# A change to a kernel

A Trainium2 kernel in Tile. Each change is traced through the code before it is run; then its result is given, and at the end why.

## The inputs

From the reference program:

~~~python
D_MODEL = 1024
BATCH = 1
SEQ = 512
DEPTH = 1
N_MEM = 256
D_FF = 2816
NORM_EPS = 1e-6
NEG_INF = -1e30
FORCE_SCORE = 1e4
NSA_HEADS = 8
NSA_GROUPS = 2
NSA_HPG = NSA_HEADS // NSA_GROUPS
NSA_HEAD_DIM = 64
CMP_BLOCK = 32
CMP_STRIDE = 16
CMP_HIDDEN = 256
SEL_BLOCK = 64
SEL_TOPK = 16
WINDOW = 512
WIN_QBLOCK = 128
SEL_QCHUNK = 16
REL_BUCKETS = 32
REL_MAX_DIST = 128
DN_HEADS = 4
DN_HEAD_DIM = 128
DN_CONV = 4
DN_CHUNK = 64
X_HEADS = 4
X_HEAD_DIM = 128
N_BRANCH = 3
NSA_Q = NSA_HEADS * NSA_HEAD_DIM
NSA_KV = NSA_GROUPS * NSA_HEAD_DIM
DN_W = DN_HEADS * DN_HEAD_DIM
X_W = X_HEADS * X_HEAD_DIM
IN_SPLITS = (NSA_Q, 6 * NSA_KV, 3 * NSA_HEADS, 3 * DN_W, DN_HEADS, DN_HEADS, DN_W, X_W)
IN_WIDTH = NSA_Q + 6 * NSA_KV + 3 * NSA_HEADS + 3 * DN_W + 2 * DN_HEADS + DN_W + X_W
kernel_name = "hybrid_nsa_deltanet_memory_macaron_block"
~~~

The reference program's inputs, by name, type and shape:

~~~text
x: float32 [1, 512, 1024]
mem: float32 [1, 256, 1024]
ffn1_pre_norm: float32 [1, 1024]
ffn1_w_gate: float32 [1, 1024, 2816]
ffn1_w_up: float32 [1, 1024, 2816]
ffn1_w_down: float32 [1, 2816, 1024]
ffn1_post_norm: float32 [1, 1024]
mix_pre_norm: float32 [1, 1024]
w_in: float32 [1, 1024, 3872]
cmp_pos_k: float32 [1, 32, 64]
cmp_pos_v: float32 [1, 32, 64]
cmp_k_w1: float32 [1, 2048, 256]
cmp_k_w2: float32 [1, 256, 64]
cmp_v_w1: float32 [1, 2048, 256]
cmp_v_w2: float32 [1, 256, 64]
rel_bias: float32 [32, 8]
dn_conv_w: float32 [1, 4, 1536]
dn_a_log: float32 [1, 4]
dn_dt_bias: float32 [1, 4]
dn_out_norm: float32 [1, 128]
mem_norm: float32 [1, 1024]
w_mem_kv: float32 [1, 1024, 1024]
w_branch_nsa: float32 [1, 512, 1024]
w_branch_dn: float32 [1, 512, 1024]
w_branch_mem: float32 [1, 512, 1024]
w_branch_gate: float32 [1, 1024, 3072]
w_out: float32 [1, 1024, 1024]
mix_post_norm: float32 [1, 1024]
ffn2_pre_norm: float32 [1, 1024]
ffn2_w_gate: float32 [1, 1024, 2816]
ffn2_w_up: float32 [1, 1024, 2816]
ffn2_w_down: float32 [1, 2816, 1024]
ffn2_post_norm: float32 [1, 1024]
~~~

## The kernel

This version passes the check below. Parts that the changes do not touch are left out, as marked.

~~~python
import contextlib
import math
import numpy as np
import concourse.bass as bass
import concourse.tile as tile
from concourse import mybir
from concourse._compat import with_exitstack
F32 = mybir.dt.float32
F32R = mybir.dt.float32r
BF16 = mybir.dt.bfloat16
I32 = mybir.dt.int32
AF = mybir.ActivationFunctionType
OP = mybir.AluOpType
AX = mybir.AxisListType
P = 128
D = 1024
KT = 8
TB = 4
SEQ = 512
NMEM = 256
DFF = 2816
FT = DFF // P
NH = 8
EPS = 1e-6
NEG = -1e30
RL, NJ = 640, 63
RC = RL + 16 * NJ
# ... lines 28 to 34 stand in the diff
        pool = lambda name, **k: ctx.enter_context(tc.tile_pool(name=name, **k))
        self.sp = pool("sp", bufs=2)
        self.cp = pool("cp", bufs=1)
        self.ring, self.ringi = None, 0
        self.nload, self.pool_every = 0, 0
        self.tp = pool("tp", bufs=2)
# ... lines 41 to 50 left out
        pw = self.bank("o", "warm")
        for _ in range(PRM.get("warm", 10)):
# ... lines 53 to 55 left out
        x = self.load_x(a["x"], tbs=(0, 1), c=slice(0, 512))
# ... lines 57 to 60 left out
        self.x0 = x
# ... lines 62 to 66 left out
    def mm(self, name="pmm"):
        return self.bank("mm", name)
    def bank4(self, i):
        return [self.bank(t, "acc_" + t) for t in (("mm", "mm", "o", "r"), ("e", "e", "s", "s"))[i]]
# ... lines 71 to 99 left out
        self.mmark = t.matmul(out, lh, rl, start=False, stop=last)
# ... lines 101 to 107 left out
        v.tensor_scalar(m, ss, float(scale), float(eps), op0=OP.mult, op1=OP.add)
# ... lines 109 to 118 left out
    RK = -0.5 * 0.375**3
# ... lines 120 to 122 left out
        v.tensor_scalar(m, s1, float(scale), s0, op0=OP.mult, op1=OP.add)
# ... lines 124 to 145 left out
    def norm(self, xs, tbs, spread=False, junk=()):
        nc = self.nc
        n = len(tbs)
        ss = self.sp.tile([P, n], F32, tag=f"ss{n}", name="ss")
# ... lines 150 to 159 left out
    def transp(self, xs, which, hi, lo, tbs, tags=("e",), ks=range(KT), full=None):
        nc = self.nc
        n = len(tbs)
        t = slice(tbs[0] * P, tbs[0] * P + n * P)
        for k0 in ks[::2]:
            pts = self.bank(tags[k0 // 2 % len(tags)], "ptr").rearrange("p (j t) -> p j t", j=2)
            for j in range(2):
                for i, b in enumerate(tbs):
                    nc.tensor.transpose(pts[:, j, i * P : (i + 1) * P], xs[b][:, (k0 + j) * P : (k0 + j + 1) * P], self.ident)
            for j in range(2):
                k, pt = k0 + j, pts[:, j]
                g = self.gpre[:, which, k : k + 1]
                i1 = nc.scalar.activation(hi[:, k, t], pt, AF.Copy, scale=g)
                i2 = nc.vector.scalar_tensor_tensor(lo[:, k, t], pt, g, hi[:, k, t].bitcast(F32), op0=OP.mult, op1=OP.subtract)
                if full:
                    nc.scalar.activation(full(k), pt, AF.Copy, scale=g)
        return i1, i2
    def normT(self, xs, which, hi, lo, tbs, tags=("e",)):
        self.norm(xs, tbs)
        self.transp(xs, which, hi, lo, tbs, tags)
# ... lines 180 to 186 left out
    def rowscale(self, xs, tbs, RB, engs, tag, after=None):
        nc = self.nc
        n = len(tbs)
        ss = self.sp.tile([P, n], F32, tag=f"ss{n}", name="ss")
# ... lines 191 to 211 left out
    def post_gain(self, gname, f, gb):
        self.nc.sync.dma_start(gb.rearrange("p h d -> p (h d)"), self.a[gname].partition_broadcast(P))
        if f != 1.0:
            self.nc.vector.tensor_scalar(gb, gb, float(f), None, op0=OP.mult)
        return gb
    def postnorm(self, acc, x, gb, sc, tbs, store, tmp, pre=None, s2=None, early=False):
        nc = self.nc
        n = len(tbs)
        pre = pre or {}
        if s2 is None:
            s2 = self.sp.tile([P, 2, n], F32, tag="s2", name="s2")
            self.sumsq(acc[0], s2, 0, n)
        else:
            s2 = s2[:, :, tbs[0] % s2.shape[2] :][:, :, :n]
        def gain(h):
            for i in range(n):
                if (h, i) not in pre:
                    t = pre[h, i] = tmp()
                    nc.vector.tensor_tensor(t, acc[h][i], gb[:, h], op=OP.mult)
        if early:
            gain(0)
        self.sumsq(acc[1], s2, 1, n)
        if early:
            gain(1)
        ss = self.sp.tile([P, n], F32, tag="ssp", name="ssp")
        nc.vector.tensor_tensor(ss, s2[:, 0], s2[:, 1], op=OP.add)
        r = self.rsqrt(ss, n, sc * sc / D, EPS, "rp")
        if sc != 1.0:
            nc.vector.tensor_scalar(r, r, float(sc), None, op0=OP.mult)
        gain(0)
        gain(1)
        for i, b in enumerate(tbs):
            for h in range(2):
                c = slice(h * 512, h * 512 + 512)
                nc.vector.scalar_tensor_tensor(x[b][:, c], pre[h, i], r[:, i : i + 1], x[b][:, c], op0=OP.mult, op1=OP.add)
            nc.sync.dma_start(store[b * P : (b + 1) * P], x[b])
    def ffn_tile(self, n, f, t, xh, xl, RB, H, banks=None, tags=("mm", "mm"), pre=None):
# ... lines 249 to 261 left out
            (nc.vector if w <= PRM["sgv"] else nc.gpsimd).tensor_tensor(sg[:, :r], sg[:, :r], RB, op=OP.mult)
# ... lines 263 to 265 left out
    S_A11, S_A12, S_A22, S_S3, S_S1, S_S4, S_S2 = range(7)
# ... lines 267 to 270 left out
    def fast_tokens(self, xh, xl, RB, room):
        nc, v = self.nc, self.nc.vector
        T4 = [P, 4, 256]
        b11, b21, b22, t1, t2, t3, t4, b12 = f = [room[:, 2 * i : 2 * i + 2].rearrange("p a (b t) -> p (a b) t", t=256) for i in range(8)]
# ... lines 275 to 289 left out
        def step(k, after=None):
            if k < 2:
                first = quarter((b11, b21)[k], k)
            elif k == 4:
                first = v.tensor_tensor(t1, b11, b12, op=OP.subtract)
                v.tensor_tensor(t3, b12, b22, op=OP.subtract)
            elif k == 5:
                first = v.scalar_tensor_tensor(t2, t1, -1.0, b22, op0=OP.mult, op1=OP.subtract)
                v.tensor_tensor(t4, t2, b21, op=OP.add)
            else:
                first = split(*((0, 5), (4, 1, 3), (6, 2))[k - 6])
            if after is not None:
                self.order(first, after)
        return step, full
    def fast_room(self, st):
        quads = [st.tile([P, 4, 512], F32, name=f"fq{i}") for i in range(2)]
        self.fr = quads, st.tile([P, 2, 512], F32, name="fs"), [st.tile([P, 256], F32, name=f"s7{i}") for i in range(2)]
# ... lines 307 to 310 left out
        self.sets = [self.fast_set([s])]
# ... lines 312 to 314 left out
    def hidden_parts(self, x1, n):
        dw = x1.enter_context(self.tc.tile_pool(name=f"dw{n}", bufs=1))
        new = lambda n, w, nm: dw.tile([P, n, w], F32R, name=nm)
        gb = dw.tile([P, 2, 512], F32, name="gb")
        lor = new(3, 512, "lor")
        l1 = new(FT // 2, 256, "Hl1")
        dw.tile([P, 7 * 256], F32, name="gap")
        self.wx = x1.enter_context(self.tc.tile_pool(name=f"wy{n}", bufs=1))
        self.own = 3
        new = lambda n, w, nm, d=x1.enter_context(self.tc.tile_pool(name=f"dv{n}", bufs=1)): d.tile([P, n, w], F32R, name=nm)
        hh, l0 = new(FT, 256, "Hh"), new(FT // 2, 256, "Hl0")
        return hh, [x[:, k] for x in (l0, l1) for k in range(FT // 2)], [lor[:, i] for i in range(3)], gb
    def fast_load(self, g, u, S, X):
# ... lines 328 to 341 left out
        for i, (x, c) in enumerate(((s, slice(3, 5)), (q[:, 2:], slice(5, 7)))):
# ... lines 343 to 345 left out
    def fast_tile(self, f, S, T, banks, s7, H, side=()):
        g, up = self.fast_prods(S, T, banks, s7, side=side)
        sg = self.tp.tile([P, SEQ], F32, tag="tmpa", bufs=2, name="sg")
        self.nc.scalar.activation(sg, g, AF.Silu)
        self.nc.vector.tensor_tensor(H[:, f], sg, up, op=OP.mult)
    def fast_prods(self, S, T, banks, s7, mid=(), side=()):
        nc, v, te = self.nc, self.nc.vector, self.nc.tensor
        hi, lo = S
        a, q7, g, u = banks
        a, q7, u = a[:, :256], q7[:, :256], u[:, :256]
        def prod(out, w, t, start=False):
            th, tl = T[t]
            for k in range(4):
                c = slice(k * P, k * P + P)
                wh, wl = hi[:, w, c], lo[:, w, c]
                m = lambda x, y, **kw: te.matmul(out, x, y, skip_group_check=True, **kw)
# ... lines 362 to 368 stand in the diff
        prod(q7, self.S_S3, self.T_T3, True)
        for f in mid[:1]:
            f()
        prod(a, self.S_S2, self.T_T2)
        nc.scalar.activation(u, a, AF.Copy, scale=-1.0)
        prod(g[:, :256], self.S_A12, self.T_B21)
        nc.scalar.copy(s7, q7)
        prod(a, self.S_S1, self.T_T1)
        nc.scalar.copy(g[:, 256:], a)
        prod(u, self.S_A22, self.T_T4)
# ... lines 379 to 381 left out
        v.tensor_tensor(up[:, 256:], s7, a, op=OP.subtract)
        v.tensor_tensor(up[:, :256], u, s7, op=OP.add)
        prod(g[:, 256:], self.S_S4, self.T_B22)
        return g, up
    def fast_phase(self, n, f0, xh, xl, RB, H, step, side=()):
        quads, sums, s7 = self.fr
        gu = lambda f: (self.a[f"ffn{n}_g"][f], self.a[f"ffn{n}_u"][f])
        banks = [[self.bank(t, "s" + t) for t in ("mm", "r" if i else "o", "e", "s")] for i in range(2)]
        for i in range(2):
            last = self.ffn_tile(n, f0 + i, slice(0, SEQ), xh, xl, RB, H, banks[i][2:])
            if not i:
                step(8, last)
        self.fast_load(*gu(f0 + 2), self.sets[0], (quads[0], sums))
        self.sets.append(self.fast_set([self.cp.tile([P, KT * SEQ], F32R, tag=g, name="f" + g) for g in ("xth", "xtl")]))
        self.fast_load(*gu(f0 + 3), self.sets[1], (quads[1], sums))
# ... lines 397 to 403 stand in the diff
        if p is None:
            p = self.mm("pfm")[:, : t.stop - t.start]
        n = 4 * len(ws)
        for k in range(n):
            wh, wl = ws[k // 4]
            c = slice((k % 4) * P, (k % 4) * P + P)
            self.mm3(p, wh[:, c], wl[:, c], xh[:, k, t], xl[:, k, t], k == 0, k == n - 1)
        return p
    def hsplit(self, H, Hh, Hl, k, t):
        return self.split(Hh[:, k], Hl[k], H[:, k, t])
    def down_half(self, Hh, Hl, wname, kts, tbs, acc, h, lor=(), step=None, t0=0):
        lag = len(lor) and len(lor) + 1
        ws = {}
        def mm(i, k):
            t = slice(tbs[i] * P - t0, tbs[i] * P - t0 + P)
            self.mm3(acc[i], Hh[:, k, t], Hl[k][:, t], *ws[k], k == 0, k == kts - 1)
        for k in range(kts):
            lo = lor[k - kts + lag - 1] if k > kts - lag else None
            ws[k] = self.wload(self.a[wname][h, k], lo=lo)
            if step:
                step(k)
            for i in range(1 if k >= kts - lag else len(tbs)):
                mm(i, k)
        for i in range(1, len(tbs)):
            for k in range(kts - lag, kts):
                mm(i, k)
    def weight_sums(self, w, n, cuts=4):
        g = self.nc.gpsimd
        nh = self.a[w].shape[1] // 2
        T = [self.dr.tile([nh, P, 512], F32, name=f"T{n}{i}") for i in range(4)]
# ... lines 434 to 444 stand in the diff
        pool = lambda name: x1.enter_context(self.tc.tile_pool(name=f"{name}{n}", bufs=1))
        dw = pool("dw")
        gb = dw.tile([P, 2, 512], F32, name="gb")
        self.sraw = [dw.tile([P, 4, 256], F32, name=f"sraw{i}") for i in range(2)]
        self.q7 = dw.tile([P, 2, 512], F32, name="q7")
        self.c2 = dw.tile([P, 2, 2, 512], F32, name="c2")
        lor = [dw.tile([P, 2, 512], F32R, name=f"lor{i}") for i in range(lors)]
        self.wx = None
        if lors < 4:
            self.wx = pool("wy")
            self.own = 6
        dv = pool("dv")
        ch = lambda nm: dv.tile([P, 4, 256], F32R, name=nm)
        sh2, sh3, sl2, sl3 = (ch(x) for x in ("sh2", "sh3", "sl2", "sl3"))
        if lors == 4:
            dv.tile([P, 128], F32, name="gap")
        dv = pool("dz")
        sl0, sl1, sh0, sh1 = (ch(x) for x in ("sl0", "sl1", "sh0", "sh1"))
        self.sring = [sh0, sh1, sh2, sh3], [sl0, sl1, sl2, sl3]
        return gb, lor
    def down7_banks(self):
        b4, c4 = self.bank8()
        return b4[:2], c4[:2], c4[2:], b4[2:]
    def down7_ring(self, los):
        rings = [self.cp.tile([P, KT, SEQ], t, tag=g, name=n) for t, g, n in ((F32, "xth", "ringr"), (F32R, "xtl", "ringh"))]
        two = lambda x: [x[:, i : i + 2] for i in range(0, x.shape[1], 2)]
        self.wring = two(rings[0]), two(rings[1]), los
    def down7(self, H, w, T, banks, done, ringed, lor=()):
# ... lines 473 to 475 left out
        sraw, q7, c2 = self.sraw, self.q7, self.c2
# ... lines 477 to 479 left out
        tt, st = v.tensor_tensor, v.scalar_tensor_tensor
        def s3(k, n):
# ... lines 482 to 484 left out
        def s2(k, n):
# ... lines 486 to 489 left out
        def s4(k, n):
# ... lines 491 to 527 left out
        for m, (acc, src, make, start, end, lag) in enumerate(seq):
# ... lines 529 to 536 left out
            def mm(i, k):
# ... lines 538 to 544 left out
            for g, ks in enumerate(groups):
                for k in ks:
                    if k in cuts:
# ... lines 548 to 552 left out
                        last = tt(low, f, hi.bitcast(F32), op=OP.subtract)
                        ops.update({k + i: (hi[:, i], low[:, i]) for i in range(n)})
                ws.update(weights(m, src, ks, lo.pop() if g >= hold and lo else None))
                for i in range(1 if g >= hold else 2):
                    for k in ks:
                        mm(i, k)
            if end and lag:
                end(0)
            for ks in groups[hold:]:
                for k in ks:
                    mm(1, k)
            for i in range(1 if lag else 0, 2) if end else ():
                end(i)
            done(m)
    def load_x(self, src, x=None, after=None, tbs=range(TB), c=slice(0, D)):
        if x is None:
            ts = [self.tp.tile([P, 2, D], F32, tag=t, name=t, bufs=1) for t in ("xa", "xb")]
            x = [ts[b // 2][:, b % 2] for b in range(TB)]
        for b in tbs:
            i = self.nc.sync.dma_start(x[b][:, c], src[b * P : (b + 1) * P, c])
            if after is not None:
                self.order(i, after)
        return x
    def order(self, later, earlier, how=mybir.DependencyClass.NoSync):
        d = mybir.DependencyInfo(how, mybir.DependencyReason.DATA)
        self.tc.add_manual_dep(getattr(later, "ins", later), getattr(earlier, "ins", earlier).name, d, reason="order")
# ... lines 579 to 592 stand in the diff
        self.mem_out(p, d[0][:, h * NMEM : (h + 1) * NMEM])
    def mem_out(self, p, d):
        t = self.tp.tile([P, 512], F32, tag="tmpb", name="mkv", bufs=2)[:, : p.shape[1]]
        self.nc.scalar.copy(t, p)
        self.nc.sync.dma_start(d, t)
    def mem_v(self, mh, ml, d):
        pv = [self.mm("pmv0"), self.mm("pmv1")]
        for k in range(KT):
            wh, wl = self.wload(self.a["mem_v"][0, k])
            for b in range(2):
                t = slice(b * P, b * P + P)
                self.mm3(pv[b], mh[:, k, t], ml[:, k, t], wh, wl, k == 0, k == KT - 1)
        for b in range(2):
            self.mem_out(pv[b], d[1][:, b * 512 : (b + 1) * 512])
    def tm_prod(self, wname, n, uh, ul):
        ps = [self.bank(t, "ptm") for t in ("mm", "mm", "o", "r")]
        for k in range(KT):
            wh, wl = self.wload(self.a[wname][k], n)
            for b in range(TB):
                t = slice(b * P, b * P + P)
                self.mm3(ps[b][:, :n], uh[:, k, t], ul[:, k, t], wh, wl, k == 0, k == KT - 1)
        return ps
    def in_vs(self, uh, ul, mp, vt):
        nc = self.nc
        sm = mp.tile([P, TB, 32], F32, name="sm")
        ps = self.tm_prod("w_vs", 288, uh, ul)
# ... lines 619 to 628 left out
    def dn_scalars(self, sm, mp):
# ... lines 630 to 656 left out
        gb = mp.tile([P, 32], F32, name="gbt")
# ... lines 658 to 703 left out
        ss = dp.tile([P, TB], F32, tag="dss", name="dss", bufs=4)
# ... lines 705 to 716 left out
        T = (dp if s else self.da).tile(T4, F32, tag="qkT"[s::2], name="qkT"[s::2], bufs=4 if s else 1)
# ... lines 718 to 760 left out
    def dn_subst(self, h, dp):
        nc, v, g = self.nc, self.nc.vector, self.nc.gpsimd
        NB = 16 * TB
# ... lines 764 to 767 left out
        B = self.da.tile([NB, 2, 16, 16], F32, tag="Bi", name="Bi", bufs=1)
# ... lines 769 to 802 left out
        T1 = []
        for i in range(2):
            p = psb("s", "pt1")[:, :, :64]
            T1.append(dp.tile(T4, F32, tag="T1", name="T1", bufs=2))
# ... lines 807 to 835 left out
        ps, po, S = R["p"], R["o"], R["S"]
# ... lines 837 to 844 left out
            (nc.scalar.copy if PRM.get("vnc", "s") == "s" else v.tensor_copy)(vns[i], ps[i][:, 1])
# ... lines 846 to 860 left out
        ss = dp.tile([P, 2, TB], F32, tag="oss", name="oss", bufs=2)
# ... lines 862 to 951 left out
                nc.tensor.matmul(d["ph"][64 * which : 64 * which + 64], Xs[which][:, m].rearrange("p g c -> p (g c)"),
                                 w1[:, k, which], start=m == 0, stop=m == 15)
# ... lines 954 to 1021 left out
    def q_stack(self, i, qT):
        nc = self.nc
        res = []
        for g in range(2):
            A = self.qa[:, 2 * (i % 2) + g]
# ... lines 1027 to 1052 left out
    def nsa_pt(self, Pm, ap_):
        nc, v, te = self.nc, self.nc.vector, self.nc.tensor
        Pm, after = Pm
        PT = ap_.tile([P, 1280], F32, tag="PT", name="PT", bufs=2)
# ... lines 1057 to 1066 left out
            q = (nc.scalar.copy if PRM.get("ptc", "svs")[bank] == "s" else v.tensor_copy)(dst, pt[:, :o])
# ... lines 1068 to 1109 left out
    def merge_tile(self, br, j, uh, ul, oh, ol, mg, first, gate=None, pair=None):
        nc, v = self.nc, self.nc.vector
        pg = gate if gate is not None else self.prod_fm(self.wload2(self.a["w_gate"][br * 8 + j]), uh, ul)
        t = self.tp.tile([P, SEQ], F32, tag="tmpa", bufs=2, name="tg")
        nc.scalar.activation(t, pg, AF.Tanh, scale=0.5)
        pp = pair if gate is not None else self.branch(br, j, oh, ol)
        if first:
            return v.scalar_tensor_tensor(mg[:, j], t, 1.0, pp, op0=OP.add, op1=OP.mult)
        t2 = self.tp.tile([P, SEQ], F32, tag="tmpb", bufs=2, name="tg2")
        v.scalar_tensor_tensor(t2, t, 1.0, pp, op0=OP.add, op1=OP.mult)
        return nc.gpsimd.tensor_tensor(mg[:, j], mg[:, j], t2, op=OP.add)
    def token_sums(self, k, uh, ul, tt, hi, lo):
        v = self.nc.vector
        q = lambda x, i, j: x[:, 4 * i : 4 * i + 4, 256 * j : 256 * j + 256].bitcast(F32)
        h, l = (lambda i, j: q(uh, i, j)), (lambda i, j: q(ul, i, j))
        op = lambda o, x, y, f: v.tensor_tensor(o, x, y, op=f)
        A, B = tt[:, 0], tt[:, 1]
        if k == 0:
            op(A, h(0, 0), h(0, 1), OP.subtract)
            op(B, l(0, 0), l(0, 1), OP.subtract)
            op(A, A, B, OP.add)
        elif k == 1:
            v.scalar_tensor_tensor(B, A, -1.0, h(1, 1), op0=OP.mult, op1=OP.subtract)
            op(B, B, l(1, 1), OP.subtract)
        elif k == 2:
            op(B, B, h(1, 0), OP.add)
            op(B, B, l(1, 0), OP.add)
        else:
            op(A, h(0, 1), h(1, 1), OP.subtract)
# ... lines 1139 to 1147 stand in the diff
            with contextlib.ExitStack() as x:
                if off:
                    x.enter_context(self.tc.high_priority(offset=off))
                task[t[0]](*map(int, t[1:]))
    def run(self):
        nc, tc, a = self.nc, self.tc, self.a
        dx1 = self.dr.tile([SEQ, D], F32, name="dx1")
        dx2 = self.dr.tile([SEQ, D], F32, name="dx2")
        with tc.tile_pool(name="f1", bufs=1) as fp, contextlib.ExitStack() as x1:
            x = self.x0
            xh, xl = self.xt()
            RB = self.cp.tile([P, 256], F32, name="RB")
            H = fp.tile([P, FT, SEQ], F32, name="H")
            pre, last, mark, early = {}, {}, {}, {}
            def feat(i, k):
                last[i] = self.transp(x, 0, xh, xl, (2 * i, 2 * i + 1), PRM["t0"], (2 * k, 2 * k + 1), full if i else None)
            def tile(f, i, tags):
                t = slice(256 * i, 256 * i + 256) if i < 2 else slice(0, 512)
                p = early.pop(f, None)
                mark[f, i] = self.ffn_tile(1, f, t, xh, xl, RB, H, p, (("mm", "mm"), ("o", "r"))[tags], p)
            def weights(f, i, c):
                pre[f, i, c] = self.wload(a["ffn1_" + "gu"[i]][f][:, c * 512 : c * 512 + 512])
            def half(f, c):
                if c == 0:
                    early[f] = [self.bank(t, "p" + n)[:, :256] for t, n in zip((("mm", "mm"), ("o", "r"))[f], "gu")]
                for i in (1, 0):
                    w = pre.pop((f, i, c))
                    for k in range(4 * c, 4 * c + 4):
                        j = slice(k % 4 * P, k % 4 * P + P)
                        self.mm3(early[f][i], w[0][:, j], w[1][:, j], xh[:, k, :256], xl[:, k, :256], k == 0, k == 7)
# ... lines 1178 to 1180 left out
            task = {
                "t": feat,
                "w": weights, "P": half,
                "x": lambda: self.load_x(a["x"], x, last[0][0], tbs=(2, 3)),
                "y": lambda: self.load_x(a["x"], x, tbs=(0, 1), c=slice(512, D)),
                "n": lambda: self.norm(x, (2, 3), junk=[H[:, i].bitcast(BF16) for i in (3, 4)]),
                "c": consts,
                "R": lambda i: self.rowscale(x, (2 * i, 2 * i + 1), RB, PRM["rs"][i], "es"[i], PRM["ra"][i] and last.get(i)),
                "F": tile,
            }
            with tc.tile_pool(name="wx0", bufs=1) as self.wx:
# ... lines 1192 to 1198 stand in the diff
                part(0)
                part(1)
                tile(3, 2, 0)
                step(4, mark[0, 1])
                step(5, mark[0, 1])
# ... lines 1204 to 1250 stand in the diff
            zg = self.tp.tile([P, TB, 4, P], F32, tag="xa", name="zg", bufs=1)
            odh = self.cp.tile([P, 4, SEQ], F32R, tag="mth", name="odh")
            odl = self.cp.tile([P, 4, SEQ], F32R, tag="mtl", name="odl")
            vt = big[:, :1024].rearrange("p (b c) -> p b c", b=TB)
            qT = mp.tile([P, 4, SEQ], F32, tag="qT", name="qT")
            qT = [qT[:, i] for i in range(4)]
            self.cw = mp.tile([P, 12, 4], F32, name="cw")
            self.dnog = mp.tile([P, 1], F32, name="dnog")
            def proj(dst, w, scale=1.0):
                p = self.prod_fm(self.wload2(w), uh, ul)
                nc.scalar.activation(dst, p, AF.Copy, scale=scale)
            with tc.tile_pool(name="cm", bufs=1) as cmp_, tc.tile_pool(name="da", bufs=1) as self.da, tc.tile_pool(name="dn", bufs=1) as dp:
                st, ys, Xs, R, E, sc = [{} for _ in range(4)], {}, {}, [{}, {}], {"cm": cmp_}, []
# ... lines 1264 to 1266 left out
                conv = lambda h, s: ys.update({(h, s): self.dn_conv(h, s, uh, ul)})
                task = {
                    "i": lambda: E.update(sm=self.in_vs(uh, ul, mp, vt)),
                    "w": small,
                    "a": lambda: sc.extend(self.dn_scalars(E["sm"], mp)),
                    "z": lambda: self.in_z(uh, ul, zg),
                    "c": conv,
                    "h": lambda h, s: self.dn_head(h, s, ys[h, s], sc, dp, st[h]),
                    "r": lambda h: self.dn_rows(h, sc, st[h]),
                    "l": lambda h: self.dn_lt(h, st[h], dp),
                    "k": lambda h: self.dn_qk(h, st[h], dp),
                    "b": lambda i: R[i].update(Dc=self.dn_subst(2 * i, dp)),
                    "e": lambda i: self.dn_double(2 * i, st, R[i]["Dc"], dp),
# ... lines 1280 to 1291 left out
            with tc.tile_pool(name="at", bufs=1) as ap_:
# ... lines 1293 to 1296 left out
                E, om, done = {}, [], set()
# ... lines 1298 to 1300 left out
                    E["mark"] = self.merge_tile(br, j, uh, ul, *src(br), mg, j not in done, **kw)
                    done.add(j)
                st = contextlib.ExitStack()
                am = st.enter_context(tc.tile_pool(name="am", bufs=1))
# ... lines 1305 to 1310 left out
                def mem_q(h):
                    E["G", h] = am.tile([P, SEQ], F32, tag="mq", name="mq", bufs=2)
                    proj(E["G", h], a["w_mq"][h])
                def mem_s(h, pr):
                    if pr == 0:
                        E["A", h] = am.tile([P, 2, SEQ], F32, tag="PT", name="PTm", bufs=2)
                    self.mem_soft(h, pr, E["G", h], mkT, E["A", h], am)
                def mem_o(h):
                    if not om:
                        om.extend(self.cp.tile([P, 4, SEQ], F32R, tag=t, name="o" + t) for t in ("mth", "mtl"))
                    self.mem_pv(h, E["A", h], mvt, *om)
                mem = {"L": load_mem, "G": mem_q, "A": mem_s, "U": mem_o}
                with tc.tile_pool(name="at2", bufs=1) as a2:
# ... lines 1324 to 1340 left out
                    task = {
# ... lines 1342 to 1351 left out
                with st, tc.tile_pool(name="ms", bufs=1) as ms:
                    sums, s7 = ms.tile([P, 2, 512], F32, name="msum"), ms.tile([P, 256], F32, name="ms7")
                    mset = self.fast_set([ms.tile([P, 2 * 7 * 512 + 64], F32R, name="mset")])
                    def homes():
                        hi = ap_.tile([P, 4 * 1024 + 64], F32R, tag="KA", name="uhi")
                        E["hi"] = [hi[:, o : o + 1024].rearrange("p (k t) -> p k t", k=4) for o in (0, 3104, 1024, 2048)]
                        E["lo"] = [t[:, i] for t in [self.tp.tile([P, 2, 4, 256], F32R, tag=t, name="u" + t, bufs=1) for t in ("xa", "xb")] for i in range(2)]
                        E["lo"][1] = ms.tile([P, 1056], F32R, name="ulo")[:, 32:].rearrange("p (k t) -> p k t", k=4)
                        E["tt"] = mp.tile([P, 2, 4, 256], F32, tag="qT", name="utt")
# ... lines 1361 to 1364 left out
                    def gates(br, j, br2, j2):
                        if "fq" not in E:
                            E["fq"] = mp.tile([P, 4, 512], F32, tag="qT", name="mfq")
                        w = self.a["w_gate"]
                        self.fast_load(w[br * 8 + j], w[br2 * 8 + j2], mset, (E["fq"], sums))
                    def pair(br, j, br2, j2):
                        q = lambda x, i, k: x[:, 4 * i : 4 * i + 4, 256 * k : 256 * k + 256]
                        T = [(q(uh, i, k), q(ul, i, k)) for i, k in ((0, 0), (1, 0), (1, 1))]
# ... lines 1373 to 1384 left out
                    mark = E["mark"]
                    self.pool_every = 0
                with tc.tile_pool(name="mo", bufs=1) as ap2:
# ... lines 1388 to 1392 left out
                    b4, c4 = self.bank8()
                    accs = [[b4[:2], b4[2:]], [c4[:2], c4[2:]]]
                    pres = iter([t[:, i] for t in self.pn_tiles() for i in range(4)])
                    xh, xl = self.xt()
                    E = {}
                    def down(i, h):
                        self.down_half(mgh, [mgl[:, k] for k in range(KT)], "w_out", KT, (2 * i, 2 * i + 1), accs[i][h], h)
                    def gain():
                        E["gb"] = self.post_gain("mix_post", 1.0, ap2.tile([P, 2, 512], F32, name="gb"))
                    def sums(i):
                        E["s", i] = self.sp.tile([P, 2, 2], F32, tag="s2", name="s2")
# ... lines 1404 to 1407 left out
                    task = {
# ... lines 1409 to 1416 left out
        with tc.tile_pool(name="f2", bufs=1) as fp, contextlib.ExitStack() as x1:
            H = fp.tile([P, FT, SEQ], F32, name="H")
            n = PRM["sf2"]
            st = contextlib.ExitStack()
            with st, contextlib.ExitStack() as sw:
                self.fast_homes(st.enter_context(tc.tile_pool(name="st2", bufs=1)))
                self.wx = sw.enter_context(tc.tile_pool(name="wx2", bufs=1))
                step, full = self.fast_tokens(xh, xl, None, H[:, FT - 16 :])
                m = {}
                for i, t in enumerate((slice(0, 256), slice(256, 512))):
                    for f in range(n):
                        m[f, i] = self.ffn_tile(2, f, t, xh, xl, None, H, None, ("o", "r") if f % 2 else ("mm", "mm"))
                        if not i and not f:
                            with tc.high_priority(offset=PRM.get("x2o", 0)) if PRM.get("x2o", 0) else contextlib.nullcontext():
                                self.transp(x, 3, xh, xl, (2, 3), PRM["t3"][1], full=full)
                step(0, m[1, 1])
                step(1, m[1, 1])
                m[2] = self.ffn_tile(2, 2, slice(0, SEQ), xh, xl, None, H)
                step(4, m[1, 1])
                step(5, m[1, 1])
                step(6, m[1, 1])
                m[3] = self.ffn_tile(2, 3, slice(0, SEQ), xh, xl, None, H)
                step(7, m[2])
                sw.close()
                self.wx = None
                self.fast_room(st.enter_context(tc.tile_pool(name="su2", bufs=1)))
                self.fast_phase(2, 4, xh, xl, None, H, step)
            gb, lor = self.down7_homes(2, x1, 4)
            x = []
            banks = self.down7_banks()
            lo4 = self.cp.tile([P, 4, 512], F32R, tag="mtl", name="lo4")
            self.down7_ring(lor + [lo4[:, :2], lo4[:, 2:]])
            pre = self.cp.tile([P, 4, 512], F32, tag="mth", name="pre")
            pre = iter([pre[:, i % 4] for i in range(8)])
            tmp = lambda: next(pre)
            def done(m):
# ... lines 1453 to 1462 stand in the diff
                if m == 6:
                    for i in range(2):
                        self.ending([banks[1][i], banks[2][i]], x, gb, i, self.out, tmp)
            self.down7(H, "ffn2_d", self.T2, banks, done, lambda m, k: m or k > 5)
def host_layout(i):
    def wA(w):
# ... lines 1469 to 1475 left out
    a["mem"] = i["mem"][0]
# ... lines 1477 to 1481 left out
    pre = [i["ffn1_pre_norm"][0], i["mix_pre_norm"][0], i["mem_norm"][0], i["ffn2_pre_norm"][0]]
    a["gains_pre"] = np.stack([g.reshape(KT, P).T for g in pre], axis=1)
# ... lines 1484 to 1488 left out
    vs = np.concatenate([kv[:, 3], kv[:, 5], w_in[:, 1280:1304], w_in[:, 2844:2848], w_in[:, 2840:2844]], axis=1)
    a["w_vs"] = vs.reshape(KT, P, 288)
# ... lines 1491 to 1545 left out
        if TAPS is None or (TAPS and name not in TAPS):
# ... lines 1547 to 1553 left out
~~~

## The check

Each version is built for the chip and then run in the instruction-level simulator with its race detector on. The run must end, and the outputs must be finite and agree with the reference within bounds. A version can fail by a data race, a semaphore race, a deadlock, NaN or inf, wrong values, a read of memory that it has not written, or a refusal by the build. The simulator fills memory that was never written with NaN and refuses most reads of bytes that still belong to an earlier tile. Tile gives a tile its slot at its first write; tiles of one tag take their slots in the order in which the code first writes them, while other ready work may be reordered; a deadlock over slots is found when the kernel is built.

## Change 1, to the kernel above

~~~diff
--- before.py
+++ after.py
@@ -28,7 +28,7 @@
 C_ID, C_TRI, C_NEG, C_LVL, C_EYE, C_END = 0, 128, 256, 384, 768, 1024
 M_BM, M_HB = 0, 8
 PAD = 88
-PRM = {'order': ['i', 'a', 'w', 'c01', 'h01', 'r0', 'c00', 'c10', 'c02', 'l0', 'h00', 'h02', 'c11', 'c12', 'k0', 'h10', 'c22', 'h12', 'h11', 'c21', 'r1', 'k1', 'l1', 'h21', 'h22', 'b0', 'e0', 'z', 'c20', 'r2', 'h20', 'c32', 'l2', 'c31', 'd00', 'k2', 'h31', 'r3', 'd01', 'l3', 'b1', 'd02', 'x0', 's00', 'e1', 'd10', 'c30', 'h32', 'x1', 'h30', 'd11', 's01', 's02', 's03', 'q3', 'p0', 'd12', 'o0', 'p1', 'k3', 'q0', 'p2', 'p3', 's10', 'p4', 'q1', 'p5', 's11', 'p6', 'p7', 's12', 's13', 'o1', 'q2', 'f'], 'dma': {'l': 'sync', 'b': 'sync', 'd': 'scalar', 'c': 'sync', 'r': 'sync'}, 'off': {'b0': 300, 'h31': 400, 'r1': 50, 'h32': 50, 'h11': 100, 'h12': 200, 'd10': 100, 'A01': 100, 'A10': 100, 'A11': 50, 'A20': 400, 'A31': 100, 'A21': 20, 'x0': 20, 'x1': 20, 'L': 200, 'S001': 400, 'S311': 400, 'A30': 100, 'r0': 400, 'd02': 20, 's11': 100, 'V20': 400, 'l3': 100, 'q1': 20, 'f': 100, 'l1': 50, 'h20': 100, 'h22': 100, 'r3': 50, 'P010': 50, 'y': 100, 'h02': 50, 'S101': 20, 'A00': 100, 'Q0': 50, 'Q1': 200, 'Q2': 50, 'Q3': 50, 'P110': 400, 'V31': 400, 'd01': 200, 'o0': 400, 'p0': 50, 'p2': 400, 'p4': 400, 'p5': 400, 'p6': 400, 'p7': 20, 'b1': 200, 'h01': 100, 'P201': 400, 'e0': 100, 'e1': 100, 'o1': 20, 'q0': 50, 'q2': 20, 'h21': 20, 'd11': 200, 'p3': 400, 'U0': 100, 'c11': 20, 's00': 200, 'P011': 400, 'M14': 200, 'c20': 50, 'k2': 20, 'M03': 20, 'V00': 400, 'V01': 400, 'V10': 400, 'V11': 400, 'V21': 400, 'V30': 400, 'l2': 200, 'h00': 400, 'G0': 20, 'S210': 20, 'P101': 200, 'i': 100, 'G2': 100, 'M11': 20, 'F2324': 200, 'S201': 100, 's12': 200, 'P301': 50, 'P311': 200, 'W3': 100}, 'ph': 'e', 'po': 'ss', 'xpd': (0, 1, 2), 'order2': ['K1', 'K0', 'B', 'M10', 'Q0', 'C0', 'Q1', 'S000', 'C3', 'S001', 'P000', 'P001', 'C1', 'S010', 'P010', 'C2', 'S011', 'V00', 'Q2', 'S101', 'S100', 'P011', 'S110', 'V01', 'M12', 'P100', 'W0', 'P101', 'S111', 'Q3', 'P110', 'M14', 'S200', 'V10', 'P111', 'S210', 'V11', 'P200', 'M15', 'S201', 'P201', 'S211', 'W1', 'V20', 'P211', 'P210', 'V21', 'S301', 'W2', 'S300', 'S311', 'P301', 'M11', 'P300', 'L', 'M13', 'S310', 'G2', 'V30', 'M16', 'G0', 'P311', 'P310', 'V31', 'W3', 'M17'], 'order0': ['d0', 'p0', 'n0', 't0', 'd1', 'k2', 'k0', 'p2', 'p3', 'n1', 'v', 'k3', 'k1', 't1'], 'order3': ['s2', 's3', 's7', 's6', 's5', 's1', 's0', 's4', 'd00', 'd01', 'd11', 'g', 'p0', 'd10', 'n0', 'p1', 't0', 'n1'], 't3': (('mm', 'r'), ('e', 's')), 'pool': {'W2': 2, 's13': 3, 'k0': 0, 'k1': 0, 'k2': 0, 'k3': 2, 'p3': 1, 'C0': 1, 'C1': 0, 'C2': 0, 'C3': 2, 'S310': 0, 'L': 3, 'd11': 3, 'p0': 1, 'p1': 1, 'p2': 1, 'p4': 2, 'p5': 1, 'p6': 1, 'p7': 1, 'S311': 0, 'h01': 1, 'h00': 2, 'h02': 0, 'h10': 0, 'h11': 0, 'h12': 0, 'h22': 0, 'h21': 2, 'h20': 0, 'h31': 0, 'h30': 3, 'h32': 0, 'i': 0, 'P011': 2, 'c21': 0, 'd01': 2, 'S000': 0, 'S001': 0, 'S010': 0, 'S011': 0, 'S100': 0, 'S101': 0, 'S110': 0, 'S111': 0, 'S200': 0, 'S201': 0, 'S210': 0, 'S211': 0, 'S300': 0, 'S301': 0, 'M24': 2, 'G2': 2, 'A01': 0, 'M10': 0, 'M15': 2, 'M12': 2, 'M14': 2, 'M13': 2, 'M17': 2, 'M11': 2, 'M16': 2, 'M23': 0, 'M27': 3, 'M01': 2, 'M00': 2, 'M03': 0, 'M07': 2, 'M06': 1, 'M22': 2, 'M04': 2, 'M20': 2, 'M26': 2, 'M02': 0, 'M21': 2, 'M25': 2, 'M05': 2, 'c11': 1, 'o1': 3, 'P000': 2, 'P001': 1, 'P010': 2, 'P100': 2, 'P101': 2, 'P110': 2, 'P111': 2, 'P200': 2, 'P201': 2, 'P210': 2, 'P211': 2, 'P301': 0, 'P300': 3, 'P310': 1, 'P311': 2, 'c12': 0, 'b1': 1, 'x0': 0, 'x1': 0, 'V21': 0, 'c30': 0, 'c01': 0, 'c02': 0, 'c00': 0, 'c10': 0, 'c22': 0, 'c20': 0, 'c31': 3, 'c32': 0, 's01': 3, 'A31': 0, 'd12': 0, 'y': 2, 'G0': 2, 'G1': 2, 'G3': 0, 'U3': 0, 'W3': 2, 'r1': 2, 's12': 3, 'U2': 0, 'Q0': 2, 'Q1': 2, 'Q2': 2, 'Q3': 1, 's00': 3, 's02': 2, 's03': 3, 's10': 2, 's11': 3, 'e1': 2, 'd00': 1, 'U0': 0, 'U1': 0, 'l2': 0, 'd02': 2, 'K1': 3, 'V11': 0, 'V00': 2, 'r2': 0, 'l3': 3, 'T3': 0, 'F0001': 0, 'A21': 3, 'q1': 3, 'o0': 0}, 'pool3': {'d00': 3, 'd01': 3, 'd10': 0, 'd11': 0, 'p1': 2, 't1': 3, 't0': 3, 's5': 2, 's7': 2, 's1': 2, 's0': 2, 's3': 2, 's6': 2, 's2': 2, 's4': 2, 'q0': 1}, 'pool0': {'t0': 2}, 'off0': {'p3': 20, 'n1': 50, 'k2': 200, 'k1': 20, 'p2': 100, 'p0': 400}, 'off3': {'s1': 20, 's5': 200, 'g': 50, 't0': 200, 'd10': 200, 'p0': 200, 'n0': 200}, 'tt': ('e', 's'), 'order_s': ['w000', 't00', 'w010', 't01', 'P00', 'w110', 'y', 'w100', 't03', 't02', 'P10', 'w011', 'w001', 'P01', 'w111', 'R0', 'w101', 'F000', 'P11', 'x', 'n', 't10', 't12', 'F200', 't11', 'F101', 't13', 'F110', 'B', 'F211', 'F011', 'c'], 't0': ('e', 's'), 'rs': ((0, 0), (0, 0)), 'ra': (1, 1), 'warm': 8, 'pools': {'F000': 0, 'F101': 0, 'F200': 0, 'F011': 0, 'F110': 0, 'F211': 0, 'w10': 0, 'w11': 1, 't00': 0, 't01': 0, 't02': 0, 't03': 0, 't13': 0, 't10': 0, 't11': 0, 't12': 0, 'w00': 0, 'w01': 0, 'w000': 0, 'P01': 0}, 'ptc': 'vvs', 'cva': 'v', 'offs': {'t13': 100, 'R1': 400, 't03': 20, 't02': 20, 'w001': 100, 'w110': 20, 'R0': 200, 'P11': 20}, 'vnc': 's', 'sp3': 0, 'hsc': 'vv', 'sf2': 2, 'psc': 'vvvv', 'sp1': 0, 'vbs': 'v', 't1c': 'vs', 'sgv': 256, 'nset': 1, 'order4': ['T0', 'A00', 'A01', 'T1', 'G1', 'T2', 'T3', 'F0001', 'M07', 'G3', 'D0001', 'A10', 'A11', 'F0203', 'A30', 'A31', 'U1', 'D0203', 'U0', 'A20', 'U3', 'A21', 'F0405', 'U2', 'D0405', 'F0620', 'D0620', 'F2122', 'D2122', 'F2324', 'D2324', 'F2526', 'D2526', 'M27'], 'gon2': 0}
+PRM = {'order': ['i', 'a', 'w', 'c01', 'h01', 'r0', 'c00', 'c10', 'c02', 'l0', 'h00', 'h02', 'c11', 'c12', 'k0', 'h10', 'c22', 'h12', 'h11', 'c21', 'r1', 'k1', 'l1', 'h21', 'h22', 'b0', 'e0', 'z', 'c20', 'r2', 'h20', 'c32', 'l2', 'c31', 'd00', 'k2', 'h31', 'r3', 'd01', 'l3', 'b1', 'd02', 'x0', 's00', 'e1', 'd10', 'c30', 'h32', 'x1', 'h30', 'd11', 's01', 's02', 's03', 'q3', 'p0', 'd12', 'o0', 'p1', 'k3', 'q0', 'p2', 'p3', 's10', 'p4', 'q1', 'p5', 's11', 'p6', 'p7', 's12', 's13', 'o1', 'q2', 'f'], 'dma': {'l': 'sync', 'b': 'sync', 'd': 'scalar', 'c': 'sync', 'r': 'sync'}, 'off': {'b0': 300, 'h31': 400, 'r1': 50, 'h32': 50, 'h11': 100, 'h12': 200, 'd10': 100, 'A01': 100, 'A10': 100, 'A11': 50, 'A20': 400, 'A31': 100, 'A21': 20, 'x0': 20, 'x1': 20, 'L': 200, 'S001': 400, 'S311': 400, 'A30': 100, 'r0': 400, 'd02': 20, 's11': 100, 'V20': 400, 'l3': 100, 'q1': 20, 'f': 100, 'l1': 50, 'h20': 100, 'h22': 100, 'r3': 50, 'P010': 50, 'y': 100, 'h02': 50, 'S101': 20, 'A00': 100, 'Q0': 50, 'Q1': 200, 'Q2': 50, 'Q3': 50, 'P110': 400, 'V31': 400, 'd01': 200, 'o0': 400, 'p0': 50, 'p2': 400, 'p4': 400, 'p5': 400, 'p6': 400, 'p7': 20, 'b1': 200, 'h01': 100, 'P201': 400, 'e0': 100, 'e1': 100, 'o1': 20, 'q0': 50, 'q2': 20, 'h21': 20, 'd11': 200, 'p3': 400, 'U0': 100, 'c11': 20, 's00': 200, 'P011': 400, 'M14': 200, 'c20': 50, 'k2': 20, 'M03': 20, 'V00': 400, 'V01': 400, 'V10': 400, 'V11': 400, 'V21': 400, 'V30': 400, 'l2': 200, 'h00': 400, 'G0': 20, 'S210': 20, 'P101': 200, 'i': 100, 'G2': 100, 'M11': 20, 'F2324': 200, 'S201': 100, 's12': 200, 'P301': 50, 'P311': 200, 'W3': 100}, 'ph': 'e', 'po': 'ss', 'xpd': (0, 1, 2), 'order2': ['K1', 'K0', 'B', 'M10', 'Q0', 'C0', 'Q1', 'S000', 'C3', 'S001', 'P000', 'P001', 'C1', 'S010', 'P010', 'C2', 'S011', 'V00', 'Q2', 'S101', 'S100', 'P011', 'S110', 'V01', 'M12', 'P100', 'W0', 'P101', 'S111', 'Q3', 'P110', 'M14', 'S200', 'V10', 'P111', 'S210', 'V11', 'P200', 'M15', 'S201', 'P201', 'S211', 'W1', 'V20', 'P211', 'P210', 'V21', 'S301', 'W2', 'S300', 'S311', 'P301', 'M11', 'P300', 'L', 'M13', 'S310', 'G2', 'V30', 'M16', 'G0', 'P311', 'P310', 'V31', 'W3', 'M17'], 'order0': {4: ['p2', 'n1', 't1'], 5: ['k0', 'k1'], 6: ['p0', 'p1', 'k2', 'n0', 'v', 'k3', 't0']}, 'order3': ['s2', 's3', 's7', 's6', 's5', 's1', 's0', 's4', 'd00', 'd01', 'd11', 'g', 'p0', 'd10', 'n0', 'p1', 't0', 'n1'], 't3': (('mm', 'r'), ('e', 's')), 'pool': {'W2': 2, 's13': 3, 'k0': 0, 'k1': 0, 'k2': 0, 'k3': 2, 'p3': 1, 'C0': 1, 'C1': 0, 'C2': 0, 'C3': 2, 'S310': 0, 'L': 3, 'd11': 3, 'p0': 1, 'p1': 1, 'p2': 1, 'p4': 2, 'p5': 1, 'p6': 1, 'p7': 1, 'S311': 0, 'h01': 1, 'h00': 2, 'h02': 0, 'h10': 0, 'h11': 0, 'h12': 0, 'h22': 0, 'h21': 2, 'h20': 0, 'h31': 0, 'h30': 3, 'h32': 0, 'i': 0, 'P011': 2, 'c21': 0, 'd01': 2, 'S000': 0, 'S001': 0, 'S010': 0, 'S011': 0, 'S100': 0, 'S101': 0, 'S110': 0, 'S111': 0, 'S200': 0, 'S201': 0, 'S210': 0, 'S211': 0, 'S300': 0, 'S301': 0, 'M24': 2, 'G2': 2, 'A01': 0, 'M10': 0, 'M15': 2, 'M12': 2, 'M14': 2, 'M13': 2, 'M17': 2, 'M11': 2, 'M16': 2, 'M23': 0, 'M27': 3, 'M01': 2, 'M00': 2, 'M03': 0, 'M07': 2, 'M06': 1, 'M22': 2, 'M04': 2, 'M20': 2, 'M26': 2, 'M02': 0, 'M21': 2, 'M25': 2, 'M05': 2, 'c11': 1, 'o1': 3, 'P000': 2, 'P001': 1, 'P010': 2, 'P100': 2, 'P101': 2, 'P110': 2, 'P111': 2, 'P200': 2, 'P201': 2, 'P210': 2, 'P211': 2, 'P301': 0, 'P300': 3, 'P310': 1, 'P311': 2, 'c12': 0, 'b1': 1, 'x0': 0, 'x1': 0, 'V21': 0, 'c30': 0, 'c01': 0, 'c02': 0, 'c00': 0, 'c10': 0, 'c22': 0, 'c20': 0, 'c31': 3, 'c32': 0, 's01': 3, 'A31': 0, 'd12': 0, 'y': 2, 'G0': 2, 'G1': 2, 'G3': 0, 'U3': 0, 'W3': 2, 'r1': 2, 's12': 3, 'U2': 0, 'Q0': 2, 'Q1': 2, 'Q2': 2, 'Q3': 1, 's00': 3, 's02': 2, 's03': 3, 's10': 2, 's11': 3, 'e1': 2, 'd00': 1, 'U0': 0, 'U1': 0, 'l2': 0, 'd02': 2, 'K1': 3, 'V11': 0, 'V00': 2, 'r2': 0, 'l3': 3, 'T3': 0, 'F0001': 0, 'A21': 3, 'q1': 3, 'o0': 0}, 'pool3': {'d00': 3, 'd01': 3, 'd10': 0, 'd11': 0, 'p1': 2, 't1': 3, 't0': 3, 's5': 2, 's7': 2, 's1': 2, 's0': 2, 's3': 2, 's6': 2, 's2': 2, 's4': 2, 'q0': 1}, 'pool0': {'t0': 2}, 'off0': {'p2': 200, 'p0': 400, 'p1': 100, 'n0': 50}, 'off3': {'s1': 20, 's5': 200, 'g': 50, 't0': 200, 'd10': 200, 'p0': 200, 'n0': 200}, 'tt': ('e', 's'), 'order_s': ['w000', 't00', 'w010', 't01', 'P00', 'w110', 'y', 'w100', 't03', 't02', 'P10', 'w011', 'w001', 'P01', 'w111', 'R0', 'w101', 'F000', 'P11', 'x', 'n', 't10', 't12', 'F200', 't11', 'F101', 't13', 'F110', 'B', 'F211', 'F011', 'c'], 't0': ('e', 's'), 'rs': ((0, 0), (0, 0)), 'ra': (1, 1), 'warm': 8, 'pools': {'F000': 0, 'F101': 0, 'F200': 0, 'F011': 0, 'F110': 0, 'F211': 0, 'w10': 0, 'w11': 1, 't00': 0, 't01': 0, 't02': 0, 't03': 0, 't13': 0, 't10': 0, 't11': 0, 't12': 0, 'w00': 0, 'w01': 0, 'w000': 0, 'P01': 0}, 'ptc': 'vvs', 'cva': 'v', 'offs': {'t13': 100, 'R1': 400, 't03': 20, 't02': 20, 'w001': 100, 'w110': 20, 'R0': 200, 'P11': 20}, 'vnc': 's', 'sp3': 0, 'hsc': 'vv', 'sf2': 2, 'psc': 'vvvv', 'sp1': 0, 'vbs': 'v', 't1c': 'vs', 'sgv': 256, 'nset': 1, 'order4': ['T0', 'A00', 'A01', 'T1', 'G1', 'T2', 'T3', 'F0001', 'M07', 'G3', 'D0001', 'A10', 'A11', 'F0203', 'A30', 'A31', 'U1', 'D0203', 'U0', 'A20', 'U3', 'A21', 'F0405', 'U2', 'D0405', 'F0620', 'D0620', 'F2122', 'D2122', 'F2324', 'D2324', 'F2526', 'D2526', 'M27'], 'gon2': 0}
 class Body:
     def __init__(self, ctx, tc, a, out, tap):
         self.tc, self.nc, self.a, self.out, self.tap = tc, tc.nc, a, out, tap
@@ -362,7 +362,7 @@
                 m(wh, th[:, k], start=start and k == 0, stop=False)
                 m(wl, th[:, k], start=False, stop=False)
                 self.mmark = m(wh, tl[:, k], start=False, stop=k == 3)
-            if side and w in (self.S_S3, self.S_S1):
+            if side and w in (self.S_S3, self.S_A12, self.S_S1, self.S_A22):
                 side.pop(0)()
         prod(a, self.S_A11, self.T_B11, True)
         nc.scalar.copy(g[:, :256], a)
@@ -397,7 +397,7 @@
         T = [(self.thi[i], self.tlo[i]) for i in range(7)]
         for f in range(f0 + 2, FT):
             i = f % 2
-            self.fast_tile(f, self.sets[i], T, banks[i], s7[i], H, [side.pop(0) for _ in range(2) if side])
+            self.fast_tile(f, self.sets[i], T, banks[i], s7[i], H, [side.pop(0) for _ in range(4) if side])
             if f + 2 < FT:
                 self.fast_load(*gu(f + 2), self.sets[i], (quads[i], sums))
     def prod_fm(self, ws, xh, xl, t=slice(0, 512), p=None):
@@ -434,11 +434,10 @@
         v = lambda x: x.rearrange("k p n -> (k p n)").rearrange("(r c) -> r c", c=1024)
         B = lambda i, j: v(self.a[w][j, nh * i : nh * i + nh])
         t1, t2, t3, t4 = map(v, T)
-        todo = ((t1, B(0, 1), 0), (t3, B(1, 1), 0), (t1, B(0, 0), 1), (t3, B(0, 1), 1), (t2, t3, 0), (t2, B(0, 0), 1), (t4, t2, 0), (t4, B(1, 0), 1))
+        todo = ((t3, B(1, 1), 0), (t1, B(0, 1), 0), (t3, B(0, 1), 1), (t1, B(0, 0), 1), (t2, t3, 0), (t2, B(0, 0), 1), (t4, t2, 0), (t4, B(1, 0), 1))
         def piece(o, x, add, c):
             i = g.dma_start(o[c], x[c], max_dma_last_dim=2048, **({"accum_op": OP.add} if add else {}))
-            if self.mmark is not None:
-                self.order(i, self.mmark, mybir.DependencyClass.Sync)
+            self.order(i, self.mmark, mybir.DependencyClass.Sync)
         r = nh * P * 512 // 1024 // cuts
         return T, [lambda s=s, c=slice(r * j, r * j + r): piece(*s, c) for s in todo for j in range(cuts)]
     def down7_homes(self, n, x1, lors):
@@ -579,14 +578,19 @@
     def xt(self):
         return (self.cp.tile([P, KT, SEQ], F32R, tag="xth", name="xth"),
                 self.cp.tile([P, KT, SEQ], F32R, tag="xtl", name="xtl"))
-    def mem_norm(self, after=None):
+    def gain7(self, name, f, gb):
+        i = self.nc.sync.dma_start(gb.rearrange("p h d -> p (h d)"), self.a[name].partition_broadcast(P))
+        self.order(i, self.mmark)
+        for h in range(2):
+            self.nc.vector.tensor_scalar(gb[:, h], gb[:, h], f * (1, -1)[h], None, op0=OP.mult)
+    def mem_norm(self, after=None, tags=("e",)):
         mh = self.cp.tile([P, KT, NMEM], F32R, tag="mth", name="mth")
         ml = self.cp.tile([P, KT, NMEM], F32R, tag="mtl", name="mtl")
         xm = self.tp.tile([P, 2, D], F32, tag="xa", name="xm", bufs=1)
         i = self.nc.sync.dma_start(xm, self.a["mem"].rearrange("(b p) d -> p b d", p=P))
         if after is not None:
             self.order(i, after)
-        self.normT([xm[:, 0], xm[:, 1]], 2, mh, ml, (0, 1))
+        self.normT([xm[:, 0], xm[:, 1]], 2, mh, ml, (0, 1), tags)
         return mh, ml
     def mem_k(self, h, mh, ml, d):
         p = self.prod_fm(self.wload2(self.a["mem_k"][h]), mh, ml, slice(0, NMEM))
@@ -1139,9 +1143,9 @@
             op(A, A, l(0, 1), OP.add)
             op(A, A, l(1, 1), OP.subtract)
         self.split(hi, lo, (A, B, B, A)[k])
-    def tasks(self, task, order, pool0="", key="", side=(), every=1):
+    def tasks(self, task, order, pool0="", key="", side=(), every=1, after=0):
         for n, t in enumerate(order):
-            if side and n % every == 0:
+            if side and n >= after and n % every == 0:
                 side.pop(0)()
             off = PRM.get("off" + key, {}).get(t, 0)
             self.pool_every = PRM.get("pool" + key, {}).get(t, 2 if pool0 and t[0] not in pool0 else 0)
@@ -1192,7 +1196,8 @@
                 dt, dc, load, part = self.bias_table([self.cp.tile([P, n], F32, tag=t, name="room") for t, n in (("mth", 4 * 504 + P + 32), ("mtl", 4 * 504))])
                 step, full = self.fast_tokens(xh, xl, RB, H[:, FT - 16 :])
                 task["B"] = load
-                self.tasks(task, PRM["order_s"], key="s")
+                T1, side = self.weight_sums("ffn1_d", 1, 11)
+                self.tasks(task, PRM["order_s"], key="s", side=side, every=2, after=12)
                 self.pool_every = 0
                 step(0, mark[1, 1])
                 step(1, mark[2, 1])
@@ -1204,47 +1209,44 @@
                 part(2)
                 part(3)
             self.wx = None
-            with tc.tile_pool(name="st1", bufs=1) as st:
-                self.fast_room(st)
+            with tc.tile_pool(name="st1", bufs=1) as st, tc.tile_pool(name="su1", bufs=1) as su:
                 self.fast_homes(st)
+                self.fast_room(su)
                 step(6, mark[0, 1])
                 step(7, mark[3, 2])
-                self.fast_phase(1, 4, xh, xl, RB, H, step)
-            Hh, Hl, lor, gb = self.hidden_parts(x1, 1)
-            mem, acc = [], []
+                self.fast_phase(1, 4, xh, xl, RB, H, step, side)
+            gb, lor = self.down7_homes(1, x1, 2)
+            banks = self.down7_banks()
+            self.down7_ring(lor)
             tmp = lambda: self.tp.tile([P, 512], F32, tag="tmpb", bufs=2, name="pn")
             dmkv = self.dr.tile([2, P, 1024], F32, name="dmkv")
-            uh, ul = self.xt()
+            mem, E = [], {}
             def post(b):
-                i = b // 2
-                tbs = (b,) if i else (0, 1)
-                self.postnorm([h[b % 2 : b % 2 + len(tbs)] for h in acc[i]], x, gb, 1.0, tbs, dx1, tmp, early=i)
-            def down(i):
-                nonlocal x
-                def step(k):
-                    q = self.hsplit(H, Hh, Hl, k, slice(256 * i, 256 * i + 256))
-                    if k == 4 and not i:
-                        mem.extend(self.mem_norm(q))
-                    if k == 12 and not i:
-                        self.post_gain("ffn1_post", 0.5, gb)
-                    mark["d"] = q
-                for h in range(2):
-                    if not h:
-                        b4 = self.bank4(i)
-                        acc.append([b4[:2], b4[2:]])
-                    self.down_half(Hh, Hl, "ffn1_d", FT, (2 * i, 2 * i + 1), acc[i][h], h, lor if i and h else (), None if h else step, 256 * i)
-                if not i:
-                    x = self.load_x(a["x"], after=mark["d"])
+                if b == 2:
+                    acc, tbs = [[self.c2[:, h, i] for i in range(2)] for h in range(2)], (2, 3)
+                else:
+                    acc, tbs = [[banks[1][b]], [banks[2][b]]], (b,)
+                self.postnorm(acc, x, gb, 1.0, tbs, dx1, tmp, early=True)
             task = {
-                "d": down,
                 "p": post,
                 "n": lambda i: self.norm(x, (2 * i, 2 * i + 1), bool(PRM.get("sp1", 0) >> i & 1)),
-                "t": lambda i: self.transp(x, 1, uh, ul, (2 * i, 2 * i + 1), (("mm", "r"), ("e", "s"))[i]),
+                "t": lambda i: self.transp(x, 1, uh, ul, (2 * i, 2 * i + 1), ("o", "r")),
                 "k": lambda h: self.mem_k(h, *mem, dmkv),
                 "v": lambda: self.mem_v(*mem, dmkv),
             }
-            self.tasks(task, PRM["order0"], key="0")
-            self.pool_every = 0
+            def done(m):
+                nonlocal x, uh, ul
+                if m == 1:
+                    mem.extend(self.mem_norm(self.mmark, ("o", "r")))
+                if m == 2:
+                    self.gain7("ffn1_post", 0.5, gb)
+                    x = self.load_x(a["x"], after=self.mmark)
+                if m == 4:
+                    uh, ul = self.xt()
+                self.tasks(task, PRM["order0"].get(m, ()), key="0")
+                self.pool_every = 0
+            uh = ul = None
+            self.down7(H, "ffn1_d", T1, banks, done, lambda m, k: m and m < 5 or not m and k > 5, [x[:, i] for x in lor for i in range(2)][:3])
         self.wx = None
         with tc.tile_pool(name="mx", bufs=1) as mp:
             big = self.tp.tile([P, 2 * D], F32, tag="xb", name="big", bufs=1)
@@ -1453,10 +1455,7 @@
                 if m == 1:
                     x.extend(self.load_x(dx2, after=self.mmark))
                 if m == 2:
-                    i = self.nc.sync.dma_start(gb.rearrange("p h d -> p (h d)"), self.a["ffn2_post"].partition_broadcast(P))
-                    self.order(i, self.mmark)
-                    for h in range(2):
-                        nc.vector.tensor_scalar(gb[:, h], gb[:, h], 0.5 * self.RK * (1, -1)[h], None, op0=OP.mult)
+                    self.gain7("ffn2_post", 0.5 * self.RK, gb)
                 if m == 4:
                     for i in range(2):
                         self.ending([self.c2[:, 0, i], self.c2[:, 1, i]], x, gb, 2 + i, self.out, tmp)
~~~

### Trace

1. The hunks, in the diff's order.
 - `PRM`: `order0` becomes a dict keyed by product number (4, 5, 6), and `off0` is altered.
 - `fast_prods`: side pieces are popped after S3, A12, S1 and A22, where before only S3 and S1 popped.
 - `fast_phase`: each tile is handed up to 4 side pieces, not 2.
 - `weight_sums`: the first four entries of `todo` are swapped pairwise (DRAM tiles T1..T4), and the `mmark is not None` guard goes.
 - `gain7` is new (SBUF `gb`), and `mem_norm` gets `tags` (PSUM banks).
 - `tasks` gets `after`.
 - ffn1 prologue: `weight_sums("ffn1_d", 1, 11)`, with its pieces spread over `order_s`.
 - ffn1 middle: a new pool `su1`. `down7_homes`, `down7_banks`, `down7_ring` and `down7` replace `hidden_parts` and `down_half`, touching tags xth, xtl, mth, mtl, xa, xb and tmpb, tile `c2`, and all eight banks.
 - ffn2: the gain lines become a call to `gain7`.

2. `order0`. The old list holds d0, d1, p0, p2, p3, n0, n1, t0, t1, k0..k3 and v. The new dict has p2, n1, t1 at 4; k0, k1 at 5; and p0, p1, k2, n0, v, k3, t0 at 6. `post(2)` covers `tbs = (2, 3)`, so p3 is folded in, and d0 and d1 are replaced by `down7`. All four token blocks get a postnorm, a norm and a transpose, in that order. `tasks(task, PRM["order0"].get(m, ()))` runs nothing for other m. The coverage is whole.

3. Python scopes. `done` declares `nonlocal x, uh, ul`, and `uh = ul = None` binds the last two in `run` before `down7` is called. `self.xt()` runs at m == 4, before `t1` in the same call. `mem` is filled at m == 1, before `k0` at 5. The lambdas read the cells late, so they see the new values. This closes.

4. Sign and scale of the gain. `gain7` multiplies half h by `f * (1, -1)[h]`, which for ffn2 is the old expression `0.5 * self.RK * (1, -1)[h]`. In ffn1, f = 0.5, matching the old `post_gain("ffn1_post", 0.5, gb)`, and `postnorm` applies `self.rsqrt(...)` itself. A negated half 1 does not change its sum of squares. The ffn2 caller uses `c2[:, 0, i]`, `c2[:, 1, i]` at m == 4 for blocks 2 + i, and banks[1][i], banks[2][i] at m == 6 for block i; `post` takes the same operands at the same products. The values agree.

5. PSUM. `down7_banks` takes all eight banks and returns mm pair, e pair, s pair and (o, r), if `bank8` is the two `bank4` lists. At m == 1 `mem_norm` takes new tiles of tags o and r; at m == 5 `mem_k` takes mm. This is plainly safe if banks[3] has its last access by product 1 and banks[0] by product 4. The sequence `seq` is in lines 491 to 527, which are left out, so the question stays open. The final outputs lie in banks[1] and banks[2], and no new task takes e or s.

6. The tag tmpb, with `bufs=2`. `postnorm` for n = 2 with `early=True` calls `gain(0)`, which fills both slots, and then `sumsq(acc[1], ...)`. Could that close a cycle? The four `pre` tiles alone do not: the final `scalar_tensor_tensor` on `pre[0, 0]` needs only `r` and x, and can run before `gain(1)` writes. The old n = 2 call also made four tiles of this tag. A cycle would need `sumsq` or `rsqrt` to take a tmpb tile itself, and those lines are left out. No finding is taken from it.

7. Rings. xth and xtl hold raw and hi weights, and the predicate `m and m < 5 or not m and k > 5` stops using them from m = 5. The new `xt()` tiles are made in `done(4)`, after product 4 is written out in the code. This fits.

8. `mmark` in `piece`. The first pop comes at n = 12 of `order_s`. P00 stands at n = 4 and P10 at n = 10, and both run `mm3`; line 100 sets `self.mmark` beside a matmul with `stop=last`. The removed guard leaves no visible gap.

9. `todo` order. t3 = B(1,1) comes before its add of B(0,1), t1 = B(0,1) before its add of B(0,0), and t2 = t3 after t3's add. These are DRAM tiles that Tile tracks. The Trainium skill's DMA page warns that an accumulating DMA must wait for the earlier DMA's semaphore; Tile's tracking supplies that wait. The chain is unharmed as an order.

10. Number of pieces made. `[... for s in todo for j in range(cuts)]` has 8 entries times 11 cuts, so 88. With FT = 22, nh = 11 and r = 11 * 128 * 512 / 1024 / 11 = 64 rows. A tile has 704 rows, and 11 slices of 64 cover it exactly. Every one of the 88 must be called for T1..T4 to be complete.

11. Pieces called in the prologue. `order_s` has 32 entries: ten to t02, ten more to x, ten more to F211, then F011 and c. `if side and n >= after and n % every == 0` with after = 12 and every = 2 holds at n = 12, 14, 16, 18, 20, 22, 24, 26, 28 and 30. That is 10 pieces, leaving 78.

12. Pieces called in `fast_phase(1, 4, ..., side)`. The two `ffn_tile` calls take no side. `for f in range(f0 + 2, FT)` runs f = 6..21, 16 trips. Trip f = 6 takes pieces 10..13, f = 13 takes 38..41, and f = 21 takes 70..73. `fast_prods` can pop all four, after S3, A12, S1 and A22. The total is 64, so 74 of 88 are called.

13. Is there another consumer for the last 14? Between `fast_phase` and `down7` the printed code calls `down7_homes`, `down7_banks` and `down7_ring`, and none is given `side`. `down7` receives `T1`, not the list, and the inner `self.tasks(task, PRM["order0"]...)` passes no side. Nothing drains it.

14. What is missing. Pieces 66..76 are `(t4, t2, 0)`; 66..73 run, so rows 0..511 of t4 hold T2 and rows 512..703 are never written. Pieces 77..87, `(t4, B(1, 0), 1)`, never run at all. As a check of the intended count, 88 - 64 = 24 pieces would have to come from the prologue, and only 10 do. `T1[3]` is a fresh DRAM tile, `self.dr.tile([nh, P, 512], ...)`, with no other writer. `down7` takes T as weight operands of its products. The lines selecting them are left out, but T4 is one of only four sums built for it. Reading `T1[3]` in full reads 192 rows that nothing wrote, and the other rows lack the B(1,0) term.

15. Weighing. The short count holds on every schedule: 74 pieces against 88. The unwritten rows of T4 are met when their weights are loaded, before any output is formed. NaN in the outputs would be the later sign of the same fault, and the missing add would alone give wrong values. The tmpb and bank questions rest on unseen lines and rank below. The forecast is a read of DRAM that was never written.

Verdict before the run: it reads memory that it has not written, or goes out of bounds (chance of passing: 6 in 100).

### Result

The version produced NaN or inf.

~~~text
NonfiniteError: T13_115 has 65536 nan elements, 50%
~~~

## Trying a fix

Step 14 found this fault. `T13` is `T1[3]`; 65536 elements are one 128 by 512 slab. Rows 0..511 fill slabs 0..7, so the message's 50% likely is a two-slab load of slabs 7 and 8. The 14 pieces left in `side` must run before `down7`.

~~~diff
--- before.py
+++ after.py
@@ -1216,4 +1216,6 @@
                 step(7, mark[3, 2])
                 self.fast_phase(1, 4, xh, xl, RB, H, step, side)
+                for piece in side:
+                    piece()
             gb, lor = self.down7_homes(1, x1, 2)
             banks = self.down7_banks()
~~~

The loop calls pieces 74 to 87 once each, in order, so all 88 run: T4 gets its last three slabs and its B(1,0) term before `down7` loads it. Tile orders each add behind the copy of the same rows. The pieces take no slot on chip, and the build already passed. The risk left is a later fault in the products or the postnorm, which the NaN hid. Chance of passing: 84 in 100.

The patched version passed the check.

All 88 pieces now run before `down7`, and the run confirms that nothing else in the change fails the check; the patched version was not run on a chip. The patch cures the fault. It gives up placing the last 14 pieces among the tiles: they are called in one batch, each ordered after the phase's last `self.mmark`. The try's reading of slabs 7 and 8 guessed at left-out loading lines.

## Why change 1 failed

The rule that decides the case is the check's: a float32 DRAM tile that no DMA wrote holds NaN in the simulator. `weight_sums` only returns closures, and Tile orders the DMAs that the code issues; it cannot supply one that was never called. Before the change these lines had nothing to protect, since `down_half` loaded `ffn1_d` itself. The code settles that a chip would be harmed: three blocks of T4 hold whatever DRAM held, and all of T4 lacks a term.

The trace in hindsight. Steps 10 to 14 decided it, and their counts hold. Step 15 found the right read, but the verdict named the wrong form of failure: the check reported NaN, and in the DRAM tile itself, not in the outputs where step 15 expected NaN to show later.

Step 5 (banks) and step 6 (tmpb slots) rested on left-out lines. Step 5's condition on banks[0] is also one product too strict: `done(m)` is called after product m is written out, so for `mem_k` at m == 5 a last access by product 5 is enough. The patched version keeps both arrangements, so its pass shows that the build finds no slot deadlock in them and that they hold in the simulator. Step 14's claim that `down7` reads T4 also rested on left-out lines, and the message confirms it.

To carry over. When a change spreads a list of deferred DMA pieces over other loops, count the pieces made against the calls each loop makes, and look for a drain or an assertion after the last consumer.
